# A change to a kernel

A Trainium2 kernel in Tile. Each change is traced through the code before it is run; then its result is given, and at the end why.

## The inputs

From the reference program:

~~~python
D_MODEL = 1024
BATCH = 1
SEQ = 512
DEPTH = 2
HEAD_DIM = 64
N_DIFF_HEADS = 6
DIFF_QK_DIM = HEAD_DIM // 2
N_GQA_HEADS = 6
N_GQA_KV_HEADS = 2
GQA_GROUP = N_GQA_HEADS // N_GQA_KV_HEADS
N_MEM_HEADS = 4
N_MEM = 256
GRID_W = 64
Q_BLOCK = 128
ROPE_THETA = 10000.0
NORM_EPS = 1e-6
DIFF_W = N_DIFF_HEADS * HEAD_DIM
GQA_W = N_GQA_HEADS * HEAD_DIM
GQA_KV_W = N_GQA_KV_HEADS * HEAD_DIM
MEM_W = N_MEM_HEADS * HEAD_DIM
D_MIX = DIFF_W + GQA_W + MEM_W
IN_SIZES = [DIFF_W, DIFF_W, DIFF_W, DIFF_W, GQA_W, GQA_KV_W, GQA_KV_W, GQA_W, MEM_W, MEM_W]
D_IN = sum(IN_SIZES)
IN_OFFSETS = [int(v) for v in np.cumsum(IN_SIZES)[:-1]]
N_MIXERS = 4
D_FF = 2816
EPS = 1e-6
S5_GROUP = 16
S5_GROUPS = D_MODEL // S5_GROUP
S5_STATE = 64
DT_MIN = 1e-3
DT_MAX = 1e-1
CONV_W = 31
GM_CHUNK = 128
GM_E = 2 * D_MODEL
GM_HEADS = 8
AT_HEADS = D_MODEL // HEAD_DIM
PATTERNS = ((128, 1), (512, 4), (2048, 16))
N_PATTERNS = len(PATTERNS)
BLOCK = 128
NUM_BUCKETS = 32
MAX_DISTANCE = 2048
def setup_inputs(seed=0):
    out = dict(first_inputs(seed))
    for name, value in second_inputs(seed + 1).items():
        if name != "x":
            out[name + "_2"] = value
    return out
def setup_inputs(seed=0):
    import zlib
    import numpy as np
    out = dict(_drawn_inputs(seed))
    spreads = {}
    factors = {'gqa_q_norm': 8.0,
     'gqa_k_norm': 8.0,
     'mem_norm': 8.0,
     's5_a_re_2': 200.0,
     's5_b_glu_2': 24.809,
     'cv_b_in_2': 8.0,
     'cv_dw_b_2': 6.848,
     'cv_ln_b_2': 8.0,
     'cv_b_out_2': 7.793,
     'diff_lambda': 4.411,
     'diff_subln': 8.0,
     's5_a_im_2': 38.928,
     's5_log_dt_2': 41.472,
     's5_b_re_2': 54.216,
     's5_b_im_2': 53.84,
     's5_c_re_2': 53.992,
     's5_c_im_2': 53.744}
    for name, (base, spread) in spreads.items():
        noise = np.random.default_rng([zlib.crc32(name.encode()), seed]).standard_normal(out[name].shape)
        drawn = base * np.exp(spread * noise) if base else spread * noise
        out[name] = __import__('jax').numpy.asarray(drawn.astype(out[name].dtype))
    for name, factor in factors.items():
        out[name] = (out[name] * factor).astype(out[name].dtype)
    return out
~~~

## The kernel

This version passes the check below. Parts that the changes do not touch are left out, as marked.

~~~python
import math
from contextlib import ExitStack
import concourse.bass as bass
import concourse.tile as tile
from concourse import mybir
from concourse.masks import make_identity
F32 = mybir.dt.float32
F32R = mybir.dt.float32r
I32 = mybir.dt.int32
AF = mybir.ActivationFunctionType
ALU = mybir.AluOpType
AX = mybir.AxisListType
P = 128
D = 1024
# ... lines 15 to 20 stand in the diff
    for l in range(2):
        for i in range(3):
            ent.append((("D", l, i), 8, 384))
        for i in range(2):
# ... lines 25 to 32 stand in the diff
        for s in range(2):
            if s == 1:
                if i == 0:
                    ent += [(("SI", h), 8, 512) for h in range(2)]
                    ent += [(("SG", h), 8, 256) for h in range(4)]
                    ent += [(("SO", h), 8, 512) for h in range(2)]
                else:
                    ent += [(("CI", f), 8, 256) for f in range(8)]
                    ent += [(("CO", h), 8, 512) for h in range(2)]
            for f in range(NF):
                ent.append((("U", i, s, f), 8, 256))
            for h in range(2):
                ent.append((("DN", i, s, h), NF, 512))
    plan, off = {}, 0
    for key, kt, n in ent:
# ... lines 48 to 54 left out
class Kern:
    def __init__(self, ctx, tc, aps):
        self.tc, self.nc, self.a = tc, tc.nc, aps
        nc = self.nc
        self.pool = ctx.enter_context(tc.tile_pool(name="sb", bufs=1))
        self.psp = ctx.enter_context(tc.tile_pool(name="ps", bufs=1, space=bass.MemoryType.PSUM))
        self.dram = ctx.enter_context(tc.tile_pool(name="dr", bufs=1, space=bass.MemoryType.DRAM))
        self.cnt = 0
        self.ident = self.sb([P, P], F32, "ident", 1)
        make_identity(nc, self.ident)
        self.mh = self.sb([P, 1], F32, "mh", 1)
        nc.gpsimd.memset(self.mh, -0.5)
        self.fold = self.sb([P, 64], F32, "fold", 1)
# ... lines 68 to 74 stand in the diff
    def sb(self, shape, dt, tag, bufs):
        return self.pool.tile(shape, dt, tag=tag, bufs=bufs, name=self.name())
    def u4(self, shape, dt=F32):
        return self.sb(shape, dt, "u4", 10)
    def u8(self, shape, dt=F32):
        return self.sb(shape, dt, "u8", 6)
    def s2(self, shape, dt=F32):
        return self.sb(shape, dt, "s2", 5)
# ... lines 83 to 91 stand in the diff
    def act(self, k):
        return (self.act0 if k < 4 else self.act1)[:, k % 4]
    def load(self, key):
        nc = self.nc
        kt, n, off = PLAN[key]
        for k0, nk in _groups(kt, n):
            c = nk * n
            o = off + P * k0 * n
            raw = self.sb([P, 1024], F32, "raw", 2)
            nc.sync.dma_start(out=raw[:, :c], in_=self.a["W"][o:o + P * c].rearrange("(p n) -> p n", n=c))
            h = self.sb([P, 1024], F32R, "w", 10)
            l = self.sb([P, 1024], F32R, "w", 10)
            nc.scalar.activation(h[:, :c], raw[:, :c], AF.Copy)
            nc.vector.tensor_tensor(out=l[:, :c], in0=raw[:, :c], in1=h[:, :c].bitcast(F32), op=ALU.subtract)
            for k in range(nk):
                yield h[:, k * n:(k + 1) * n], l[:, k * n:(k + 1) * n]
    def mm3(self, out, lhs, rhs, start, stop):
        mm = self.nc.tensor.matmul
        mm(out, lhs[0], rhs[0], start=start, stop=False)
        mm(out, lhs[0], rhs[1], start=False, stop=False)
        mm(out, lhs[1], rhs[0], start=False, stop=stop)
# ... lines 113 to 118 left out
    def atok(self, t):
        return [(self.act(k)[:, 0, t * P:(t + 1) * P], self.act(k)[:, 1, t * P:(t + 1) * P]) for k in range(8)]
# ... lines 121 to 137 left out
        nc.scalar.activation(xn, xt, AF.Square, accum_out=ss)
        r = self.rsq(ss, 1, D * EPS, 32.0)
        for hf in range(2):
# ... lines 141 to 143 left out
    def to_parts(self, src, dst):
        nc = self.nc
        tp = self.ps("tp", [P, 4, P])
        for i in range(4):
            nc.tensor.transpose(tp[:, i], src[:, i * P:(i + 1) * P], self.ident)
        self.splith(dst[:, :, 0], dst[:, :, 1], tp)
    def act_dest(self, t):
        def dest(k0):
            return (self.act0 if k0 == 0 else self.act1)[:, :, :, t * P:(t + 1) * P]
        return dest
    def chain(self, t, y0, ss0, ps1, gpost, mul, nxt, bias=None):
# ... lines 155 to 162 left out
        nc.scalar.activation(junk, src, AF.Square, accum_out=ss1)
# ... lines 164 to 172 left out
    def half0(self, ps, gpost, bias=None):
# ... lines 174 to 181 left out
        nc.scalar.activation(junk, src, AF.Square, accum_out=ss0)
# ... lines 183 to 185 left out
        g = self.sb([P, D], F32, "gb", 1)
        self.nc.sync.dma_start(out=g, in_=self.a["gv"][row:row + 1, :].partition_broadcast(P))
        return g
    def out_proj(self, key0, key1, lhs, gpost, mul, nxt, bias=None):
        ws = list(self.load(key0))
        ys = []
        for t in range(T):
# ... lines 193 to 195 left out
            ys.append(self.half0(ps, gpost, bias))
        ws = list(self.load(key1))
        for t in range(T):
            ps = self.pjav()
            for k in range(8):
                self.mm3(ps, lhs(k, t), ws[k], k == 0, k == 7)
            self.chain(t, *ys[t], ps, gpost, mul, nxt, bias)
    def ffn(self, i, s, nxt, hook=None):
        nc = self.nc
        gts = []
        pair = None
        def gate(f, ps):
            nonlocal pair
            if f not in (4, 5) and f < 12:
                gt = self.u4([P, 2, 512], F32R)
            else:
                if f % 2 == 0:
                    pair = self.u8([P, 2, 2, 512], F32R)
# ... lines 214 to 234 stand in the diff
                    hook(0)
# ... lines 236 to 260 stand in the diff
            w = next(gen)
            for t in range(T):
                self.mm3(acc[t], lhs(k, t), w, k == 0, False)
        ws = list(gen)
        for t in range(T):
            for k in range(n1, NF):
                self.mm3(acc[t], lhs(k, t), ws[k - n1], False, k == NF - 1)
            self.chain(t, *ys[t], acc[t], gpost, 16.0, nxt)
    def attn(self, l, nxt):
        nc = self.nc
        v, g, act, mm = nc.vector, nc.gpsimd, nc.scalar, nc.tensor.matmul
        lam0 = 0.8 - 0.6 * math.exp(-0.3 * l)
        par = self.sb([P, 792], F32, "par", 1)
        rt = par[:, 0:512].rearrange("p (t e) -> p t e", t=T)
        nc.sync.dma_start(out=rt, in_=self.a["rope"])
        hg = par[:, 512:704]
        nc.sync.dma_start(out=hg, in_=self.a["hg"][l:l + 1, :].partition_broadcast(P))
# ... lines 278 to 283 stand in the diff
            gcs = self.u4([P, T, 2, 2, 64])
            for t in range(T):
                for cs in range(2):
                    for qk in range(2):
                        tb = rt[:, t, 64 + 32 * cs:96 + 32 * cs].rearrange("p (a f) -> p a f", a=2)
                        g.tensor_tensor(
                            out=gcs[:, t, cs, qk].rearrange("p (a h f) -> p a h f", a=2, h=2),
                            in0=tb.unsqueeze(2).to_broadcast([P, 2, 2, 16]),
                            in1=hg[:, 64 + 64 * qk:128 + 64 * qk].rearrange("p (a h f) -> p a h f", a=2, h=2),
                            op=ALU.mult)
            S["gcs"] = gcs
        def roped(ab, rq):
            g.tensor_tensor(out=rq[:, :, 0], in0=ab[:, 0, :, 0], in1=ab[:, 1, :, 1], op=ALU.subtract)
            g.tensor_tensor(out=rq[:, :, 1], in0=ab[:, 0, :, 1], in1=ab[:, 1, :, 0], op=ALU.add)
        def turn(st, lo, n, dst, t):
            tp = self.ps("tp", [P, 4, P])
            for i in range(n):
                nc.tensor.transpose(tp[:, i], st[:, lo + i].bitcast(F32), self.ident)
            act.activation(dst[:, 0:n, t * P:(t + 1) * P], tp[:, 0:n], AF.Copy)
# ... lines 303 to 313 stand in the diff
            vS = self.u4([P, T, 2, P], F32R)
            S["D", ci] = qT, kT, vS
# ... lines 316 to 323 stand in the diff
                        o = 32 * cs + 16 * qk
                        v.tensor_tensor(
                            out=ab[:, cs, qk * P:qk * P + P].rearrange("p (g f) -> p g f", f=16),
                            in0=ps[:, qk * P:qk * P + P].rearrange("p (g f) -> p g f", f=16),
                            in1=rt[:, t, o:o + 16].unsqueeze(1).to_broadcast([P, 8, 16]), op=ALU.mult)
# ... lines 329 to 335 stand in the diff
                for qk in range(2):
                    s = rq[:, 4 * qk:4 * qk + 4]
                    if qk == 0:
                        w = st[:, 0:4].rearrange("p g (a c e) -> p g a c e", a=2, c=2)
                        h, lo = w[:, :, 0], w[:, :, 1]
                    else:
                        w = st[:, 4:8].rearrange("p g (c a e) -> p g c a e", a=2, c=2)
                        h, lo = w[:, :, :, 0], w[:, :, :, 1]
                    self.splith(h, lo, s.unsqueeze(2).to_broadcast([P, 4, 2, 32]))
# ... lines 345 to 353 stand in the diff
            vS = self.s2([P, T, P], F32R)
            S["G", ci] = qT, kT, vS
            gcs = S["gcs"]
# ... lines 357 to 364 stand in the diff
                act.activation(xn, ps[:, 0:256].rearrange("p (h e) -> p h e", h=4), AF.Copy)
                half_split(vS[:, t, 0:64], vS[:, t, 64:128], ps[:, 256:320])
                g.tensor_tensor(out=sq, in0=xn, in1=xn, op=ALU.mult)
# ... lines 368 to 374 stand in the diff
                ab = self.s2([P, 2, 4, 64])
                for cs in range(2):
                    v.tensor_tensor(out=ab[:, cs, 0:3], in0=xn[:, 0:3], in1=gcs[:, t, cs, 0].unsqueeze(1).to_broadcast([P, 3, 64]), op=ALU.mult)
# ... lines 378 to 384 stand in the diff
                            rq[:, 3].unsqueeze(1).to_broadcast([P, 2, 64]))
# ... lines 386 to 476 stand in the diff
            kind, ci, hd, t0 = u["id"]
            if kind != "D":
                return
            e, d, c = u["e"], u["d"], self.st(2)
# ... lines 481 to 483 left out
            g.tensor_copy(d1a[:, t0, 2 * ci + hd:2 * ci + hd + 1], d[:, 0:1])
        def unit_turn(u):
            kind, ci, hd, t0 = u["id"]
            e = u["e"]
            u["parts"] = []
            if kind == "M":
                for q in range(2):
                    tp = self.ps("tp", [P, 2, 2, P])
                    for i in range(2):
                        for kt in range(2):
                            nc.tensor.transpose(tp[:, i, kt], e[:, 2 * q + i, kt * P:(kt + 1) * P], self.ident)
# ... lines 495 to 497 left out
                    lo = ptl[:, ks, c].rearrange("p k (t c) -> p t k c", t=2)
# ... lines 499 to 501 left out
            for i in range(1 if kind == "D" else 2):
                c = slice((t0 + i) * P, (t0 + i + 1) * P)
                tp = self.ps("tp", [P, T, P])
# ... lines 505 to 511 left out
        def unit_av(u):
            kind, ci, hd, t0 = u["id"]
            if kind == "D" and t0 % 2 == 0:
                return
            vS = S["M"][2] if kind == "M" else S[kind, ci][2]
            head = kind, ci, hd
            if head not in S:
                S[head] = self.ps("av")
            acc = S[head]
            nk = 2 if kind == "M" else T
            for hf in ((0, 1) if kind == "M" else (t0 // 2,)):
                c = slice(hf * 256, hf * 256 + 256)
                for kt in range(nk):
                    vs = {"D": lambda: vS[:, kt, hd], "G": lambda: vS[:, kt], "M": lambda: vS[:, kt, hd]}[kind]()
                    kp = kt + 2 * (hd % 2) if kind == "M" else kt
                    mm(acc[:, c], vs, pth[:, kp, c], start=(kt == 0), stop=False)
                    mm(acc[:, c], vs, ptl[:, kp, c], start=False, stop=(kt == nk - 1))
            u["done"] = kind == "M" or t0 >= 2
        def unit_out(u):
            if not u.get("done"):
                return
            kind, ci, hd, t0 = u["id"]
            acc = S[kind, ci, hd]
            ot = self.s2([P, 512])
            act.activation(ot, acc, AF.Copy)
            o = self.ps("tp", [P, T, 64])
            for t in range(T):
                mm(o[:, t], ot[:, t * P:(t + 1) * P], self.fold, start=True, stop=True)
            mix = S["mix"]
            if kind != "D":
                col = 384 + (3 * ci + hd) * 64 if kind == "G" else 768 + hd * 64
# ... lines 543 to 549 stand in the diff
            act.activation(os[:, 0], o, AF.Copy)
            g.tensor_tensor(out=os[:, 1], in0=os[:, 0], in1=os[:, 0], op=ALU.mult)
            ss, q = self.st(T), self.st(T)
            g.tensor_tensor(out=q, in0=d1a[:, :, head], in1=d1a[:, :, head], op=ALU.mult)
            g.tensor_scalar(out=q, in0=q, scalar1=64 * EPS, scalar2=None, op0=ALU.mult)
            v.tensor_reduce(out=ss, in_=os[:, 1], axis=AX.X, op=ALU.add)
# ... lines 556 to 616 stand in the diff
        self.out_proj(("O", l, 0), ("O", l, 1), lambda k, t: self.atok(t)[k], gpost, 32.0, nxt)
    def round_(self, out, x, mul):
        m = 12582912.0
        self.nc.vector.tensor_scalar(out=out, in0=x, scalar1=mul, scalar2=m, op0=ALU.mult, op1=ALU.add)
# ... lines 621 to 623 left out
    def small(self, n):
        return self.sb([P, n], F32, f"sm{n}", 10)
    def exp_(self, out, x, n):
        nc = self.nc
        v = nc.vector
        y, k, p, a, b = (self.small(n) for _ in range(5))
# ... lines 630 to 641 left out
        for src, dst in ((a, i), (b, j)):
# ... lines 643 to 646 left out
    def sincos(self, cos, sin, y, n):
# ... lines 648 to 670 left out
        m, mm, od, ev = (self.small(n) for _ in range(4))
# ... lines 672 to 710 left out
    def s5_params(self):
        nc, v = self.nc, self.nc.vector
        self.mats = self.dram.tile([8, P, 2, 4, 512], F32, name="mats")
        prm = self.sb([P, 792], F32, "par", 1)
# ... lines 715 to 720 left out
        dt, mag, t0 = self.small(32), self.small(32), self.small(32)
# ... lines 722 to 763 left out
        for hf in range(2):
# ... lines 765 to 771 left out
        nci = self.sb([P, 32, 32], F32, "gb", 1)
        nc.gpsimd.tensor_scalar(out=nci, in0=cc[:, 1], scalar1=-1.0, scalar2=None, op0=ALU.mult)
        self.bb, self.cc, self.nci = bb, cc, nci
    def s5_batch(self, b):
# ... lines 776 to 789 left out
        for ri in range(2):
# ... lines 791 to 806 left out
        kp = self.ps("av", [P, 4, 32])
# ... lines 808 to 810 left out
        wv = self.u8([P, 4, 512])
        for ri in range(2):
            tp = self.ps("tp", [P, 4, P])
# ... lines 814 to 819 left out
        m2 = self.u4([P, 2, 2, 4, 64])
# ... lines 821 to 839 left out
    def s5(self, nxt):
# ... lines 841 to 844 left out
        def w_in(ch):
            ws = list(self.load(("SI", ch)))
            for t in range(T):
                ps = self.ps("pj")
                for k, a in enumerate(self.atok(t)):
                    self.mm3(ps, a, ws[k], k == 0, k == 7)
                for hf in range(2):
                    nc.scalar.activation(xs[2 * ch + hf][:, :, t], ps[:, hf * 256:hf * 256 + 256].rearrange("p (j h) -> p j h", h=32), AF.Copy)
                yield
        N = [dict() for _ in range(8)]
        def block(n):
            return xs[n // 2][:, 4 * (n % 2):4 * (n % 2) + 4]
        def enter(n):
            s = N[n]
            s["wv"] = wv = self.u8([P, 4, 512])
            nc.sync.dma_start(out=wv, in_=self.mats[n, :, 0])
            s["td"] = td = self.u8([P, 4, 512])
            nc.sync.dma_start(out=td, in_=self.mats[n, :, 1])
            x = block(n)
            tp = self.ps("tp", [P, 4, P])
            for j in range(4):
# ... lines 866 to 883 stand in the diff
                v.tensor_tensor_scan(out=r[:, ri], data0=td[:, 1], data1=m1[:, ri], initial=0.0, op0=ALU.mult, op1=ALU.add)
            s["r"], s["m1"], s["m2"] = r, m1, m2
        def rotate_back(n):
            s = N[n]
            r, m1, m2, wv = s["r"], s["m1"], s["m2"], s["wv"]
            cb = wv[:, 2].unsqueeze(1).to_broadcast([P, 2, 512])
            sb = wv[:, 3].unsqueeze(1).to_broadcast([P, 2, 512])
            v.tensor_tensor(out=m1, in0=r, in1=cb, op=ALU.mult)
            v.tensor_tensor(out=m2, in0=r, in1=sb, op=ALU.mult)
            s4 = r.rearrange("p r (j c) -> p r j c", j=4)
            a4 = m1.rearrange("p r (j c) -> p r j c", j=4)
            b4 = m2.rearrange("p r (j c) -> p r j c", j=4)
# ... lines 896 to 902 left out
            yp = self.ps("av")
# ... lines 904 to 912 left out
        def turned(n):
            gb = N[n]["gb"]
            tp = self.ps("tp", [P, 4, P])
# ... lines 916 to 919 left out
        for _ in w_in(0):
# ... lines 921 to 923 left out
        late = []
        for i in range(8 + len(stages) - 1):
# ... lines 926 to 935 left out
            if rest is None:
                for n in late:
                    turned(n)
                late = []
        zt = []
        for f2 in range(4):
            ws = list(self.load(("SG", f2)))
            z2 = self.u8([P, 2, 2, 512], F32R)
            for ff in range(2):
# ... lines 945 to 949 left out
                sg, gf = self.s2([P, 512]), self.s2([P, 512])
# ... lines 951 to 955 left out
            zt.append(z2)
# ... lines 957 to 959 left out
    def conv(self, nxt):
        nc, v, g = self.nc, self.nc.vector, self.nc.gpsimd
        par = self.sb([P, 792], F32, "par", 1)
        cp = par[:, 0:288].rearrange("p (f e) -> p f e", f=8)
        nc.sync.dma_start(out=cp, in_=self.a["cvp"])
        wh = self.sb([P, 8, 31], F32R, "cvh", 1)
        wl = par[:, 288:536].rearrange("p (f e) -> p f e", f=8)
        v.tensor_copy(wh, cp[:, :, 5:36])
        v.tensor_tensor(out=wl, in0=cp[:, :, 5:36], in1=wh.bitcast(F32), op=ALU.subtract)
        ones = self.sb([P, P], F32, "ones", 1)
        g.memset(ones, 1.0)
        npe = self.NTAP
        mean = None
# ... lines 973 to 990 stand in the diff
            dg = self.u8([P, 2, 8, P], F32R), self.u4([P, 2, npe - 8, P], F32R)
            for p, w in enumerate((wh.bitcast(F32), wl)):
                for d, a, n in ((dg[0], 0, 8), (dg[1], 8, npe - 8)):
                    g.tensor_tensor(out=d[:, p], in0=self.ident.unsqueeze(1).to_broadcast([P, n, P]),
                                    in1=w[:, f, a:a + n].unsqueeze(2).to_broadcast([P, n, P]), op=ALU.mult)
            pc = self.ps("pj")
            for i in range(npe):
                d = dg[0][:, :, i] if i < 8 else dg[1][:, :, i - 8]
                self.mm3(pc, (d[:, 0], d[:, 1]), (zz[:, 0, i:i + 512], zz[:, 1, i:i + 512]), i == 0, i == npe - 1)
            if f % 2 == 0:
                ca = self.u4([P, 2, 512])
            a = ca[:, f % 2]
            v.tensor_scalar(out=a, in0=z[:, npe:npe + 512], scalar1=cp[:, f, 5 + npe:6 + npe], scalar2=cp[:, f, 2:3], op0=ALU.mult, op1=ALU.add)
            for i in range(npe + 1, 31):
                v.scalar_tensor_tensor(out=a, in0=z[:, i:i + 512], scalar=cp[:, f, 5 + i:6 + i], in1=a, op0=ALU.mult, op1=ALU.add)
            v.tensor_tensor(out=a, in0=a, in1=pc, op=ALU.add)
            cs.append(a)
            if mean is None:
                mean = self.ps("av")
            nc.tensor.matmul(mean, ones, a, start=(f == 0), stop=(f == 7))
        var = self.ps("pj")
# ... lines 1012 to 1023 left out
        rs = self.ps("pj")
# ... lines 1025 to 1031 left out
        bias = self.gain(18)
# ... lines 1033 to 1090 left out
def _layout(np, a):
    from numpy import ascontiguousarray as cont
    W = np.empty(WSIZE, np.float32)
    def put(key, w):
        kt, n, off = PLAN[key]
        v = w.reshape(kt, P, n).transpose(1, 0, 2)
        for k0, nk in _groups(kt, n):
            o = off + P * k0 * n
            W[o:o + P * nk * n] = v[:, k0:k0 + nk].reshape(-1)
    for l in range(2):
        w = a["w_in"][l]
        dq, dk, dv, dg, gq, gk, gvv, gg, mq, mg = np.split(w, np.cumsum([384, 384, 384, 384, 384, 128, 128, 384, 256])[:9], axis=1)
        for i in range(3):
            c = slice(128 * i, 128 * i + 128)
            put(("D", l, i), np.concatenate([dq[:, c], dk[:, c], dv[:, c]], 1))
        for i in range(2):
            put(("G", l, i), np.concatenate([gq[:, 192 * i:192 * i + 192], gk[:, 64 * i:64 * i + 64], gvv[:, 64 * i:64 * i + 64]], 1))
# ... lines 1108 to 1115 stand in the diff
        for s in range(2):
            w1, w3, w2 = a["ffn_w1_2"][i, s], a["ffn_w3_2"][i, s], a["ffn_w2_2"][i, s]
            for f in range(NF):
                c = slice(P * f, P * f + P)
                put(("U", i, s, f), np.concatenate([w1[:, c], w3[:, c]], 1))
            for h in range(2):
                put(("DN", i, s, h), w2[:, 512 * h:512 * h + 512])
    si = a["s5_w_in_2"][0][:, perm]
    sg = a["s5_w_glu_2"][0][perm][:, perm]
    so = a["s5_w_out_2"][0][perm]
    for h in range(2):
        put(("SI", h), si[:, 512 * h:512 * h + 512])
        put(("SO", h), so[:, 512 * h:512 * h + 512])
        put(("CO", h), a["cv_w_out_2"][0][:, 512 * h:512 * h + 512])
    for h in range(4):
        put(("SG", h), sg[:, 256 * h:256 * h + 256])
    ci = a["cv_w_in_2"][0]
# ... lines 1133 to 1172 left out
def kernel(**inputs):
# ... lines 1174 to 1179 left out
    for name in _ORDER:
        v = arrays[name]
        given[f"in_{name}"] = v
        args.append(nc.dram_tensor(f"in_{name}", v.shape, mybir.dt.from_np(v.dtype), kind="ExternalInput").ap())
    args.append(nc.dram_tensor("out_0", (P, T * D), F32, kind="ExternalOutput").ap())
# ... lines 1185 to 1188 left out
~~~

## The check

Each version is built for the chip and then run in the instruction-level simulator with its race detector on. The run must end, and the outputs must be finite and agree with the reference within bounds. A version can fail by a data race, a semaphore race, a deadlock, NaN or inf, wrong values, a read of memory that it has not written, or a refusal by the build. The simulator fills memory that was never written with NaN and refuses most reads of bytes that still belong to an earlier tile. Tile gives a tile its slot at its first write; tiles of one tag take their slots in the order in which the code first writes them, while other ready work may be reordered; a deadlock over slots is found when the kernel is built. The race detector takes semaphore waits and drains, with what follows from them, as order. Queue order serves between TensorE's matmuls and transposes, except in the row-tile case below; on another engine it does not order a compute instruction's write after an earlier compute instruction's read, whatever the distance. It also counts as data races, when nothing orders them, two engines on one PSUM bank and 32-partition quadrant, reads included; two matmuls from different row tiles of one tiling mode into one bank and quadrant; and two Pool instructions in which different Q7 cores both read or both write the same 16 partitions, the cores being counted from each operand's start partition. A wait on an engine's compute instruction covers its earlier compute instructions. Most reads of SBUF or PSUM bytes last written under another tensor's name are refused, padding included.

## Change 1, to the kernel above

~~~diff
--- before.py
+++ after.py
@@ -15,6 +15,8 @@
 T = 4
 EPS = 1e-6
 NF = 22
+DEFAULT = {"after": [3], "order": "DDDGGM",
+           "fill": [["D1", 0, 1], ["T0", 0, 1], ["D2", 6, 1], ["T1", 6, 1], ["G0", 12, 1], ["G1", 12, 1], ["T2", 14, 1], ["KV", 18, 1], ["MQ", 20, 1], ["T3", 40, 1]]}
 ALL = ("a0", "a1", "f00", "s5", "f01", "f10", "cv", "f11")
 def _plan():
     ent = []
@@ -25,8 +27,8 @@
             ent.append((("G", l, i), 8, 320))
         ent.append((("MKV", l), 8, 512))
         ent.append((("MQ", l), 8, 256))
-        for i in range(2):
-            ent.append((("GT", l, i), 8, 512))
+        for i in range(4):
+            ent.append((("GT", l, i), 8, 256))
         for i in range(2):
             ent.append((("O", l, i), 8, 512))
     for i in range(2):
@@ -68,7 +70,7 @@
         nc.vector.tensor_tensor(out=self.fold, in0=self.ident[:, 0:64], in1=self.ident[:, 64:128], op=ALU.add)
         self.act0 = self.sb([P, 4, 2, 512], F32R, "act0", 1)
         self.act1 = self.sb([P, 4, 2, 512], F32R, "act1", 1)
-        self.flip = 0
+        self.flip = self.turn = 0
     def name(self):
         self.cnt += 1
         return f"t{self.cnt}"
@@ -83,9 +85,14 @@
     def st(self, n):
         return self.sb([P, n], F32, "st", 24)
     def ps(self, tag, shape=None):
-        bufs = {"big": 2, "pj": 1, "av": 1, "tp": 2}[tag]
-        shape = shape or ([P, 2, 512] if tag == "big" else [P, 512])
-        return self.psp.tile(shape, F32, tag=tag, bufs=bufs, name=self.name())
+        bufs = {"sc": 3, "s1": 1, "pj": 1, "av": 1, "tp": 2}[tag]
+        return self.psp.tile(shape or [P, 512], F32, tag=tag, bufs=bufs, name=self.name())
+    def pair(self):
+        self.turn ^= 1
+        return self.ps("sc"), self.ps("sc" if self.turn else "s1")
+    def pj2(self):
+        self.flip ^= 1
+        return self.ps("pj" if self.flip else "s1")
     def pjav(self):
         self.flip ^= 1
         return self.ps("pj" if self.flip else "av")
@@ -214,21 +221,21 @@
                 gt = pair[:, f % 2]
             sg = self.s2([P, 512])
             gg = self.s2([P, 512])
-            nc.scalar.activation(sg, ps[:, 0], AF.Silu)
-            nc.vector.tensor_tensor(out=gg, in0=sg, in1=ps[:, 1], op=ALU.mult)
+            nc.scalar.activation(sg, ps[0], AF.Silu)
+            nc.vector.tensor_tensor(out=gg, in0=sg, in1=ps[1], op=ALU.mult)
             self.splith(gt[:, 0], gt[:, 1], gg)
             gts.append(gt)
         for f0 in range(0, NF, 2):
             if f0 == 0:
                 ws = [list(self.load(("U", i, s, f))) for f in (0, 1)]
-                pss = [self.ps("big") for f in (0, 1)]
+                pss = [self.pair() for f in (0, 1)]
                 for hf in range(2):
                     c = slice(hf * 256, hf * 256 + 256)
                     for f in (0, 1):
                         for ab in range(2):
                             for k in range(8):
                                 w = [v[:, ab * P:ab * P + P] for v in ws[f][k]]
-                                self.mm3(pss[f][:, ab, c], w, (self.act(k)[:, 0, c], self.act(k)[:, 1, c]), k == 0, k == 7)
+                                self.mm3(pss[f][ab][:, c], w, (self.act(k)[:, 0, c], self.act(k)[:, 1, c]), k == 0, k == 7)
                 for f in (0, 1):
                     gate(f, pss[f])
                 if hook:
@@ -236,25 +243,23 @@
             else:
                 for f in (f0, f0 + 1):
                     ws = list(self.load(("U", i, s, f)))
-                    ps = self.ps("big")
+                    ps = self.pair()
                     for ab in range(2):
                         for k in range(8):
                             w = [v[:, ab * P:ab * P + P] for v in ws[k]]
-                            self.mm3(ps[:, ab], w, (self.act(k)[:, 0], self.act(k)[:, 1]), k == 0, k == 7)
+                            self.mm3(ps[ab], w, (self.act(k)[:, 0], self.act(k)[:, 1]), k == 0, k == 7)
                     gate(f, ps)
                     if hook:
                         hook(f - 1)
         gpost = self.gpost_tile(12 + 3 * i + 2 * s)
         def lhs(k, t):
             return [gts[k][:, p, t * P:(t + 1) * P] for p in range(2)]
-        bg = [self.ps("big"), self.ps("big")]
-        acc = [bg[t // 2][:, t % 2] for t in range(T)]
+        acc = [*self.pair(), *self.pair()]
         for k, w in enumerate(self.load(("DN", i, s, 0))):
             for t in range(T):
                 self.mm3(acc[t], lhs(k, t), w, k == 0, k == NF - 1)
         ys = [self.half0(acc[t], gpost) for t in range(T)]
-        b2 = self.ps("big")
-        acc = [self.ps("pj"), self.ps("av"), b2[:, 0], b2[:, 1]]
+        acc = [self.ps("pj"), self.ps("av"), *self.pair()]
         gen = self.load(("DN", i, s, 1))
         n1 = 14
         for k in range(n1):
@@ -278,6 +283,8 @@
         sub = par[:, 704:768]
         d1a = par[:, 768:792].rearrange("p (t h) -> p t h", t=T)
         S = {}
+        PRM = getattr(self, "PRM", None) or DEFAULT
+        AFTER = PRM["after"]
         def tables():
             g.tensor_scalar(out=sub, in0=hg[:, 0:64], scalar1=0.5 * (1.0 - lam0) * 8.0, scalar2=None, op0=ALU.mult)
             g.tensor_scalar(out=hg[:, 64:128], in0=hg[:, 64:128], scalar1=0.125, scalar2=None, op0=ALU.mult)
@@ -303,11 +310,11 @@
         def half_split(h, lo, src):
             act.activation(h, src, AF.Copy, scale=0.5)
             v.scalar_tensor_tensor(out=lo, in0=src, scalar=0.5, in1=h.bitcast(F32), op0=ALU.mult, op1=ALU.subtract)
-        def proj(ps, lhs, ws):
+        def proj(ps, lhs, ws, n):
             for k in range(8):
                 self.mm3(ps, lhs[k], ws[k], k == 0, k == 7)
                 if k == 3:
-                    yield
+                    yield 0
         def chunk_d(ci):
             qT = self.u8([P, 4, 512], F32R)
             kT = self.u8([P, 4, 512], F32R)
@@ -316,8 +323,8 @@
             ws = list(self.load(("D", l, ci)))
             late = None
             for t in range(T):
-                ps = self.ps("pj")
-                yield from proj(ps[:, 0:384], self.atok(t), ws)
+                ps = self.pj2()
+                yield from proj(ps[:, 0:384], self.atok(t), ws, 384)
                 ab = self.s2([P, 2, 256])
                 for cs in range(2):
                     for qk in range(2):
@@ -329,7 +336,7 @@
                 self.splith(vS[:, t, :, 0:64], vS[:, t, :, 64:128], ps[:, 256:384].rearrange("p (h e) -> p h e", h=2))
                 rq = self.s2([P, 8, 32])
                 roped(ab.rearrange("p c (g h f) -> p c g h f", h=2, f=16), rq.rearrange("p g (h f) -> p g h f", h=2))
-                yield
+                yield 1
                 if late:
                     late()
                 st = self.u4([P, 8, P], F32R)
@@ -345,9 +352,8 @@
                 def late(st=st, t=t):
                     turn(st, 0, 4, qT, t)
                     turn(st, 4, 4, kT, t)
-            yield
+            yield 1
             late()
-            yield
         def chunk_g(ci):
             qT = self.u8([P, 3, 512], F32R)
             kT = self.u4([P, 2, 512], F32R)
@@ -357,8 +363,8 @@
             ws = list(self.load(("G", l, ci)))
             late = None
             for t in range(T):
-                ps = self.ps("pj")
-                yield from proj(ps[:, 0:320], self.atok(t), ws)
+                ps = self.pj2()
+                yield from proj(ps[:, 0:320], self.atok(t), ws, 320)
                 sq = self.s2([P, 4, 64])
                 xn = self.s2([P, 4, 64])
                 q4 = xn
@@ -368,7 +374,7 @@
                 ss = self.st(4)
                 v.tensor_reduce(out=ss, in_=sq, axis=AX.X, op=ALU.add)
                 r = self.rsq(ss, 4, 64 * EPS, 8.0)
-                yield
+                yield 1
                 if late:
                     late()
                 v.tensor_tensor(out=xn, in0=q4, in1=r.unsqueeze(2).to_broadcast([P, 4, 64]), op=ALU.mult)
@@ -378,7 +384,6 @@
                     v.tensor_tensor(out=ab[:, cs, 3], in0=xn[:, 3], in1=gcs[:, t, cs, 1], op=ALU.mult)
                 rq = sq
                 roped(ab.rearrange("p c h (a x f) -> p c (h a) x f", a=2, x=2), rq.rearrange("p h (a x f) -> p (h a) x f", a=2, x=2))
-                yield
                 st = self.u4([P, 5, P], F32R)
                 self.splith(st[:, 0:3, 0:64], st[:, 0:3, 64:128], rq[:, 0:3])
                 self.splith(st[:, 3].rearrange("p (c e) -> p c e", c=2), st[:, 4].rearrange("p (c e) -> p c e", c=2),
@@ -386,91 +391,97 @@
                 def late(st=st, t=t):
                     turn(st, 0, 3, qT, t)
                     turn(st, 3, 2, kT, t)
-            yield
+            yield 1
             late()
-            yield
-        def chunk_mem():
+        def chunk_mkv():
             memT = [self.u8([P, 4, 2, 256], F32R) for _ in range(2)]
             gn = self.gain(4 + l)
             for m in range(2):
                 mt = self.u4([P, D])
                 nc.sync.dma_start(out=mt, in_=self.a["mem"][:, m * D:(m + 1) * D])
                 self.prenorm(mt, gn, lambda k0: memT[k0 // 4][:, :, :, m * P:(m + 1) * P], m)
-                yield
             kT = self.u8([P, 4, 2, 256], F32R)
             vS = self.u4([P, 2, 4, P], F32R)
             ws = list(self.load(("MKV", l)))
             for m in range(2):
-                ps = self.ps("pj")
-                yield from proj(ps, [[memT[k // 4][:, k % 4, p, m * P:(m + 1) * P] for p in range(2)] for k in range(8)], ws)
+                ps = self.pj2()
+                yield from proj(ps, [[memT[k // 4][:, k % 4, p, m * P:(m + 1) * P] for p in range(2)] for k in range(8)], ws, 512)
                 st = self.u4([P, 4, 2, P], F32R)
                 kv = ps[:, 0:256].rearrange("p (h e) -> p h e", h=4).unsqueeze(2).to_broadcast([P, 4, 2, 64])
                 self.splith(st[:, :, 0].rearrange("p h (c e) -> p h c e", c=2), st[:, :, 1].rearrange("p h (c e) -> p h c e", c=2), kv)
                 half_split(vS[:, m, :, 0:64], vS[:, m, :, 64:128], ps[:, 256:512].rearrange("p (h e) -> p h e", h=4))
-                yield
+                yield 1
                 s8 = st.rearrange("p h c e -> p (h c) e")
                 k8 = kT.rearrange("p h c n -> p (h c) n")
                 turn(s8, 0, 4, k8[:, 0:4], m)
                 turn(s8, 4, 4, k8[:, 4:8], m)
+            S["MKV"] = kT, vS
+        def chunk_mq():
             qT = self.u8([P, 4, 512], F32R)
-            S["M"] = qT, kT, vS
+            S["M"] = qT, *S["MKV"]
             ws = list(self.load(("MQ", l)))
             for t in range(T):
-                ps = self.ps("pj")
-                yield from proj(ps[:, 0:256], self.atok(t), ws)
+                ps = self.pj2()
+                yield from proj(ps[:, 0:256], self.atok(t), ws, 256)
                 st = self.s2([P, 4, P], F32R)
                 q4 = ps[:, 0:256].rearrange("p (h e) -> p h e", h=4)
                 act.activation(st[:, :, 0:64], q4, AF.Copy, scale=0.125)
                 v.scalar_tensor_tensor(out=st[:, :, 64:128], in0=q4, scalar=0.125, in1=st[:, :, 0:64].bitcast(F32), op0=ALU.mult, op1=ALU.subtract)
-                yield
+                yield 1
                 turn(st, 0, 4, qT, t)
-        def chunk_gate(gc):
-            ws = list(self.load(("GT", l, gc)))
-            for t in range(T):
-                ps = self.ps("pj")
-                yield from proj(ps, self.atok(t), ws)
+        def chunk_gate(q, after=False):
+            ws = list(self.load(("GT", l, q)))
+            for t in (0, 2):
+                ps = self.pj2()
+                for i in range(2):
+                    if i:
+                        yield 0
+                    for k in range(8):
+                        self.mm3(ps[:, 256 * i:256 * i + 256], self.atok(t + i)[k], ws[k], k == 0, k == 7)
                 th = self.s2([P, 512])
                 act.activation(th, ps, AF.Tanh, scale=0.5)
-                v.scalar_tensor_tensor(out=th, in0=th, scalar=1.0, in1=ps, op0=ALU.add, op1=ALU.mult)
-                mc = S["mix"][:, t, gc * 512:(gc + 1) * 512]
-                v.tensor_tensor(out=mc, in0=mc, in1=th, op=ALU.mult)
-                if gc == 1:
-                    yield
-                    for hf in range(2):
-                        self.to_parts(S["mix"][:, t, hf * 512:(hf + 1) * 512], self.act_dest(t)(hf * 4))
-                yield
+                mc = S["mix"][:, t:t + 2, q * 256:(q + 1) * 256]
+                two = "p (t c) -> p t c"
+                t3 = th.rearrange(two, t=2)
+                v.scalar_tensor_tensor(out=t3 if after else mc, in0=t3, scalar=1.0, in1=ps.rearrange(two, t=2), op0=ALU.add, op1=ALU.mult)
+                if after:
+                    v.tensor_tensor(out=mc, in0=mc, in1=t3, op=ALU.mult)
+                yield 1
         def exps(u):
             sc = u["sc"]
-            m = sc.shape[1]
-            u["e"] = e = self.u4(list(sc.shape))
+            m = 4 if u["id"][0] == "M" else 2
+            u["e"] = e = self.u4([P, m, 1024 // m])
             mx = self.st(m)
-            v.tensor_reduce(out=mx, in_=sc, axis=AX.X, op=ALU.max, negate=True)
-            for i in range(m):
-                act.activation(e[:, i], sc[:, i], AF.Exp, bias=mx[:, i:i + 1], accum_out=u["d"][:, i:i + 1])
+            for q in range(2):
+                w = m // 2
+                part = sc[q].rearrange("p (i k) -> p i k", i=w)
+                v.tensor_reduce(out=mx[:, q * w:q * w + w], in_=part, axis=AX.X, op=ALU.max, negate=True)
+                for i in range(q * w, q * w + w):
+                    act.activation(e[:, i], part[:, i - q * w], AF.Exp, bias=mx[:, i:i + 1], accum_out=u["d"][:, i:i + 1])
         def unit_scores(u):
             kind, ci, hd, t0 = u["id"]
             if kind == "D":
                 qT, kT, _ = S["D", ci]
-                sc = self.ps("big")
+                sc = self.ps("sc"), self.ps("sc")
                 for m in range(2):
-                    mm(sc[:, m], qT[:, 2 * hd + m, t0 * P:(t0 + 1) * P], kT[:, 2 * hd + m], start=True, stop=True)
+                    mm(sc[m], qT[:, 2 * hd + m, t0 * P:(t0 + 1) * P], kT[:, 2 * hd + m], start=True, stop=True)
                 u["d"] = self.st(2)
             elif kind == "G":
                 qT, kT, _ = S["G", ci]
-                sc = self.ps("big")
+                sc = self.ps("sc"), self.ps("sc")
                 for m in range(2):
                     t = t0 + m
                     for p in range(2):
-                        mm(sc[:, m], qT[:, hd, t * P:(t + 1) * P], kT[:, p], start=(p == 0), stop=(p == 1))
+                        mm(sc[m], qT[:, hd, t * P:(t + 1) * P], kT[:, p], start=(p == 0), stop=(p == 1))
                 if t0 == 0:
                     S["d", ci, hd] = self.st(T)
                 u["d"] = S["d", ci, hd][:, t0:t0 + 2]
             else:
                 qT, kT, _ = S["M"]
-                sc = self.ps("big", [P, T, 256])
+                sc = self.ps("sc"), self.ps("sc")
                 for t in range(T):
                     for p in range(2):
-                        mm(sc[:, t], qT[:, hd, t * P:(t + 1) * P], kT[:, hd, p], start=(p == 0), stop=(p == 1))
+                        mm(sc[t // 2][:, 256 * (t % 2):256 * (t % 2) + 256], qT[:, hd, t * P:(t + 1) * P], kT[:, hd, p], start=(p == 0), stop=(p == 1))
                 u["d"] = S["d", "M", hd] = self.st(T)
             u["sc"] = sc
         def unit_mix(u):
@@ -543,7 +554,11 @@
                 d = S["d", ci if kind == "G" else "M", hd]
                 r = self.st(T)
                 v.reciprocal(out=r, in_=d)
-                v.tensor_tensor(out=mix[:, :, col:col + 64], in0=o, in1=r.unsqueeze(2).to_broadcast([P, T, 64]), op=ALU.mult)
+                mh = mix[:, :, col:col + 64]
+                os = mh if col // 256 in AFTER else self.s2([P, T, 64])
+                v.tensor_tensor(out=os, in0=o, in1=r.unsqueeze(2).to_broadcast([P, T, 64]), op=ALU.mult)
+                if os is not mh:
+                    g.tensor_tensor(out=mh, in0=mh, in1=os, op=ALU.mult)
                 return
             head = 2 * ci + hd
             os = self.s2([P, 2, T, 64])
@@ -556,61 +571,105 @@
             g.tensor_tensor(out=q, in0=q, in1=ss, op=ALU.add)
             self.pow_(q, T)
             mh = mix[:, :, head * 64:head * 64 + 64]
-            g.tensor_tensor(out=mh, in0=os[:, 0], in1=q.unsqueeze(2).to_broadcast([P, T, 64]), op=ALU.mult)
-            g.tensor_tensor(out=mh, in0=mh, in1=sub.unsqueeze(1).to_broadcast([P, T, 64]), op=ALU.mult)
+            sb = sub.unsqueeze(1).to_broadcast([P, T, 64])
+            g.tensor_tensor(out=os[:, 0], in0=os[:, 0], in1=sb, op=ALU.mult)
+            qb = q.unsqueeze(2).to_broadcast([P, T, 64])
+            if head // 4 in AFTER:
+                g.tensor_tensor(out=mh, in0=os[:, 0], in1=qb, op=ALU.mult)
+            else:
+                g.tensor_tensor(out=os[:, 0], in0=os[:, 0], in1=qb, op=ALU.mult)
+                g.tensor_tensor(out=mh, in0=mh, in1=os[:, 0], op=ALU.mult)
         for _ in chunk_d(0):
             pass
         tables()
         S["mix"] = self.sb([P, T, D], F32, "x", 1)
         pth = self.u8([P, T, 512], F32R)
         ptl = self.u8([P, T, 512], F32R)
-        units = [dict(id=("D", ci, hd, t)) for ci in range(3) for hd in range(2) for t in range(T)]
-        units += [dict(id=("G", ci, hd, t)) for ci in range(2) for hd in range(3) for t in (0, 2)]
-        units += [dict(id=("M", 0, hd, 0)) for hd in range(4)]
+        units, count = [], {"D": 0, "G": 0, "M": 0}
+        for kind in PRM["order"]:
+            ci = count[kind]
+            count[kind] += 1
+            if kind == "D":
+                units += [dict(id=("D", ci, hd, t)) for hd in range(2) for t in range(T)]
+            elif kind == "G":
+                units += [dict(id=("G", ci, hd, t)) for hd in range(3) for t in (0, 2)]
+            else:
+                units += [dict(id=("M", 0, hd, 0)) for hd in range(4)]
         n = len(units)
-        fill = [(8, chunk_d(1)), (16, chunk_d(2)), (24, chunk_g(0)), (30, chunk_g(1)), (36, chunk_mem()), (n + 6, chunk_gate(0))]
-        def step(i):
-            nonlocal fill
-            k = 2
-            while fill and k > 0:
-                try:
-                    next(fill[0][1])
-                    k -= 1
-                except StopIteration:
-                    fill.pop(0)
+        def gate_of(u):
+            kind, ci, hd, t = u["id"]
+            return {"D": 2 * ci + hd, "G": 6 + 3 * ci + hd, "M": 12 + hd}[kind] // 4
+        chunks = {"D1": chunk_d(1), "D2": chunk_d(2), "G0": chunk_g(0), "G1": chunk_g(1), "KV": chunk_mkv(), "MQ": chunk_mq()}
+        first = lambda kind, ci: min(i for i in range(n) if units[i]["id"][:2] == (kind, ci))
+        due = {"D1": first("D", 1), "D2": first("D", 2), "G0": first("G", 0), "G1": first("G", 1), "KV": first("M", 0), "MQ": first("M", 0)}
+        start = {}
+        for q in range(4):
+            chunks[f"T{q}"] = chunk_gate(q, q in AFTER)
+            own = [i for i in range(n) if gate_of(units[i]) == q]
+            if q in AFTER:
+                due[f"T{q}"], start[f"T{q}"] = n + 10, max(own) + 3
+            else:
+                due[f"T{q}"] = min(own) + 4
+        fill = [dict(name=nm, at=max(at, start.get(nm, -1)), by=by, due=due[nm], gen=chunks[nm]) for nm, at, by in PRM["fill"]]
+        half = []
+        def advance(f, end):
+            for y in f["gen"]:
+                if y == end:
+                    return True
+            fill.remove(f)
+            return False
+        def ends():
+            while half:
+                f = half.pop(0)
+                if f in fill:
+                    advance(f, 1)
+        def starts(i):
+            for f in list(fill):
+                while f in fill and f["at"] <= i and f not in half:
+                    f["at"] += f["by"]
+                    if advance(f, 0):
+                        half.append(f)
         def need(i):
-            while fill and i < n and fill[0][0] <= i:
-                for _ in fill[0][1]:
-                    pass
-                fill.pop(0)
+            for f in list(fill):
+                if f["due"] <= i:
+                    if f["name"] == "MQ":
+                        for k in fill:
+                            if k["name"] == "KV":
+                                k["due"] = -1
+                                need(i)
+                    for _ in f["gen"]:
+                        pass
+                    fill.remove(f)
         unit_scores(units[0])
         unit_scores(units[1])
         exps(units[0])
-        for i in range(n + 2):
-            if i + 2 < n:
-                need(i + 2)
+        for i in range(n + 3):
+            need(i + 2)
             if i + 2 < n:
                 unit_scores(units[i + 2])
             if i + 1 < n:
                 exps(units[i + 1])
             if 0 <= i - 1 < n:
                 unit_low(units[i - 1])
-            first = i < n and units[i]["id"][0] == "M" and units[i]["id"][2] == 0
-            if first:
+            ends()
+            mem0 = i < n and units[i]["id"][0] == "M" and units[i]["id"][2] == 0
+            if mem0:
                 unit_av(units[i - 1])
             if i < n:
                 unit_mix(units[i])
                 unit_turn(units[i])
-            if 0 <= i - 1 < n and not first:
+            if 0 <= i - 1 < n and not mem0:
                 unit_av(units[i - 1])
             if 0 <= i - 2 < n:
                 unit_out(units[i - 2])
-            step(i)
-        for _, f in fill:
-            for _ in f:
+            starts(i)
+        ends()
+        for f in list(fill):
+            for _ in f["gen"]:
                 pass
-        for _ in chunk_gate(1):
-            pass
+        for t in range(T):
+            for hf in range(2):
+                self.to_parts(S["mix"][:, t, hf * 512:(hf + 1) * 512], self.act_dest(t)(hf * 4))
         self.x = self.sb([P, T, D], F32, "x", 1)
         nc.sync.dma_start(out=self.x, in_=self.xsrc)
         gpost = self.gpost_tile(2 + l)
@@ -866,18 +925,17 @@
                 nc.tensor.transpose(tp[:, j], x[:, j].rearrange("p t h -> p (t h)"), self.ident)
             s["u"] = u = self.s2([P, 4, P])
             nc.scalar.activation(u, tp, AF.Copy)
-            s["vv"] = vv = self.ps("big")
+            s["vv"] = vv = self.pair()
             for ri in range(2):
                 for j in range(4):
-                    nc.tensor.matmul(vv[:, ri, j * P:j * P + P], wv[:, ri, j * P:j * P + P], u[:, j], start=True, stop=True)
+                    nc.tensor.matmul(vv[ri][:, j * P:j * P + P], wv[:, ri, j * P:j * P + P], u[:, j], start=True, stop=True)
         def rotate(n):
             s = N[n]
             wv, td, vv = s["wv"], s["td"], s["vv"]
             m1, m2, r = self.u4([P, 2, 512]), self.u4([P, 2, 512]), self.u4([P, 2, 512])
-            cb = wv[:, 2].unsqueeze(1).to_broadcast([P, 2, 512])
-            sb = wv[:, 3].unsqueeze(1).to_broadcast([P, 2, 512])
-            v.tensor_tensor(out=m1, in0=vv, in1=cb, op=ALU.mult)
-            v.tensor_tensor(out=m2, in0=vv, in1=sb, op=ALU.mult)
+            for ri in range(2):
+                v.tensor_tensor(out=m1[:, ri], in0=vv[ri], in1=wv[:, 2], op=ALU.mult)
+                v.tensor_tensor(out=m2[:, ri], in0=vv[ri], in1=wv[:, 3], op=ALU.mult)
             g.tensor_tensor(out=m1[:, 0], in0=m1[:, 0], in1=m2[:, 1], op=ALU.add)
             v.tensor_tensor(out=m1[:, 1], in0=m1[:, 1], in1=m2[:, 0], op=ALU.subtract)
             for ri in (1, 0):
@@ -973,18 +1031,18 @@
         cs = []
         for f in range(8):
             ws = list(self.load(("CI", f)))
-            ps = self.ps("big")
+            ps = self.pair()
             halves = [slice(0, 256), slice(256, 512)] if f == 0 else [slice(0, 512)]
             for c in halves:
                 for ab in range(2):
                     for k in range(8):
                         w = [p[:, ab * P:ab * P + P] for p in ws[k]]
-                        self.mm3(ps[:, ab, c], w, (self.act(k)[:, 0, c], self.act(k)[:, 1, c]), k == 0, k == 7)
+                        self.mm3(ps[ab][:, c], w, (self.act(k)[:, 0, c], self.act(k)[:, 1, c]), k == 0, k == 7)
             sg = self.s2([P, 512])
-            nc.scalar.activation(sg, ps[:, 1], AF.Sigmoid, bias=cp[:, f, 1:2])
+            nc.scalar.activation(sg, ps[1], AF.Sigmoid, bias=cp[:, f, 1:2])
             z = self.u4([P, 542])
             g.memset(z[:, 0:30], 0.0)
-            v.scalar_tensor_tensor(out=z[:, 30:542].rearrange("p (c t) -> p t c", t=T), in0=ps[:, 0].rearrange("p (t c) -> p t c", t=T),
+            v.scalar_tensor_tensor(out=z[:, 30:542].rearrange("p (c t) -> p t c", t=T), in0=ps[0].rearrange("p (t c) -> p t c", t=T),
                                    scalar=cp[:, f, 0:1], in1=sg.rearrange("p (t c) -> p t c", t=T), op0=ALU.add, op1=ALU.mult)
             zz = self.u8([P, 2, 542], F32R)
             self.splith(zz[:, 0], zz[:, 1], z)
@@ -1108,8 +1166,9 @@
         put(("MKV", l), a["w_mem_kv"][l])
         put(("MQ", l), mq)
         gates = np.concatenate([dg, gg, mg], 1)
+        for i in range(4):
+            put(("GT", l, i), gates[:, 256 * i:256 * i + 256])
         for i in range(2):
-            put(("GT", l, i), gates[:, 512 * i:512 * i + 512])
             put(("O", l, i), a["w_out"][l][:, 512 * i:512 * i + 512])
     perm = np.arange(D).reshape(2, 32, 16).transpose(1, 0, 2).reshape(-1)
     for i in range(2):
~~~

### Trace

1. The diff, in order.
- `DEFAULT` adds a fill table: name, first iteration, stride.
- `GT` becomes four blocks of 256 columns, in the plan and in `_layout`.
- PSUM tag `big` (2 × 2 banks) becomes `sc` 3 and `s1` 1; `pair` and `pj2` pick from them.
- `ffn`, `s5` and `conv` use pairs of one-bank tiles.
- `attn`: chunks yield 0 or 1. `chunk_mem` splits into `chunk_mkv` and `chunk_mq`. `chunk_gate` may write `mix` before the heads do, and `exps`, `unit_scores` and `unit_out` follow.
- The driver becomes `advance`, `ends`, `starts` and `need`. SBUF tags keep their counts: u4 10, u8 6, s2 5.

2. PSUM total: 3 + 1 + 1 + 1 + 2 = 8 one-bank tiles, which fits the 8 banks the Trainium skill gives per partition.
`acc = [*self.pair(), *self.pair()]` flips `turn` twice, so it always takes 3 `sc` and 1 `s1`. Four live tiles have four slots. `[self.ps("pj"), self.ps("av"), *self.pair()]` needs at most two `sc`, which free once `half0` has read them. Space closes here.

3. In ffn at f0 = 0, does the second 256-column group hurt the first in one bank? Its start clears the bits of the whole bank, but the first group has already run k = 0..7, and only bits are cleared, not data. The gate halves `ps[:, 256 * i:256 * i + 256]` likewise run one after the other, each to its end. No sum is lost.

4. `rotate` in s5: `in0=vv[ri]` in PSUM, `in1=wv[:, 2]` in SBUF, both [P, 512]. There is one PSUM tensor input, on VectorE. The new Pool instructions multiply `mh` and `os`, both SBUF. These are legal.

5. Gate order. n = 24 + 12 + 4 = 40. T0 is due at 0 + 4 = 4, so `need(i + 2)` finishes it at i = 2. Head 0 finishes with unit 3, whose `unit_out` runs at i = 5. T1: due 20, finished by i = 18; head 4 goes out at i = 21. T2: due 32, finished by i = 30; unit 29 goes out at i = 31. T3 is in AFTER and starts at max(40, 39 + 3) = 42, after unit 39 goes out at i = 41. `mix` is written before each multiply.

6. Does MQ read `S["MKV"]` too early? KV starts at i = 18 and yields 0 in m = 0; `ends` at 19 gives 1; `starts(19)` gets halfway through m = 1; `ends` at 20 gives 1; `starts(20)` ends KV and sets the key. MQ has `at` 20 and stands after KV in `fill`. The key exists.

7. The sc ring. `unit_scores(units[1])` takes tiles 2 and 3, where tile 3 needs tile 0 back, read by `exps(units[0])` later in the code. That reduction runs on another engine and depends only on scores 0, so it can go ahead. Unit j owns sc tiles 2j and 2j + 1, and here the `exps` calls read and free them in that order, so in effect tile k needs tile k − 3 released. Hence scores(23), tiles 46 and 47, needs tile 43, the second of unit 21, so it needs `exps(21)`.

8. The u8 tag, 6 slots. D0 qT, kT; `pth`, `ptl`; D1 qT, kT written from i = 2: six. D2 starts at 6, and its `late` first writes qT and kT at i = 8; scores(7), the last reader of D0, was at i = 5. This closes. G0 and G1 start at 12 and first write their qT at i = 14; scores(15), the last reader of D1, was at i = 13. Live at i = 14: pth, ptl, D2 qT, D2 kT, G0 qT, G1 qT, again six.

9. KV starts at 18. The removed `yield` after each `self.prenorm(...)` means `starts(18)` runs both prenorms and half of the first projection. The prenorms write `memT[0]` and `memT[1]`, the seventh and eighth u8 tiles. Is anything released by then? D2's qT and kT are read by `unit_scores` through unit 23, which stands at i = 21. G0's qT is read through unit 29 (i = 27), G1's through unit 35; pth and ptl live to the end. So both memT tiles must wait for scores(23).

10. Can scores(23) be brought forward? By step 7 it needs `exps(21)`, which writes `u["e"] = e = self.u4(...)`. Code order of u4 first writes: at i = 19, `exps(20)` writes e(20); then `ends()` takes KV from its yield 0 to its yield 1, where `st = self.u4([P, 4, 2, P], F32R)` is written by `splith`, and then `vS`. At i = 20 comes `exps(21)` with e(21). Tiles of one tag are first written in code order, so e(21) follows KV's `st`.

11. KV's `st` is split from `ps`, the finished projection, whose stationary operands are `memT[k // 4][:, k % 4, p, ...]`. So: memT waits for D2's u8 slots; those wait for scores(23); that waits for `exps(21)` and e(21); e(21) waits behind KV's `st`; `st` waits for memT. The circle is closed.

12. Is there a way out? More u4 slots would not help, since the order of first writes binds, not the count. Reordering ready work does not help either: each link is a data dependency, a slot release or the order within one tag. The older driver took one chunk after another, two yields per iteration. D1 and D2 have 10 yields each and G0 and G1 14 each, so its memory chunk began near i = 24, after scores(23) at i = 21.

13. Another place: the mem `kT` turn at `starts(19)` also wants a u8 slot, but memT would be released once the m = 1 projection ends, without that turn. The two `to_parts` of m = 0 also hold both `tp` slots while memT is blocked, which stalls `unit_turn(19)` as well and tightens the same knot.

14. Weighing: banks, gate order, keys and operands hold. The slot circle around KV at 18 follows from fixed counts on every schedule and lies in the first attention layer. The forecast is that the build finds a deadlock over slots. The remaining doubt is whether an unprinted line alters a lifetime.

Verdict before the run: it deadlocks (chance of passing: 10 in 100).

### Result

The version deadlocked.

~~~text
DeadlockException: Deadlock detected!
Tile t792_4173 (needed by I-4174, InstDMACopy from kernel.py::280) is waiting for a slot of tag 'par' of pool 'sb' (bufs=1); all of that tag's slots are held by t39_214.
Tile t1471_7728 (needed by I-7729, InstDMACopy from kernel.py::194) is waiting for a slot of tag 'gb' of pool 'sb' (bufs=1); all of that tag's slots are held by t718_3769.
Tile t133_679 (needed by I-680, InstMatmult from kernel.py::117) is waiting for a slot of tag 's1' of pool 'ps' (bufs=1); all of that tag's slots are held by t120_564.
Tile t202_1056 (needed by I-1057, InstDMACopy from kernel.py::108) is waiting for a slot of tag 'raw' of pool 'sb' (bufs=2); all of that tag's slots are held by t117_558, t199_1050.
Tile t118_560 (needed by I-562, InstActivation from kernel.py::111) is waiting for a slot of tag 'w' of pool 'sb' (bufs=10); all of that tag's slots are held by t102_517, t103_518, t105_523, t106_524, t108_529, t109_530, t111_535, t112_536, t115_554, t116_555.
Tile t148_802 (needed by I-803, InstMatmult from kernel.py::117) is waiting for a slot of tag 'pj' of pool 'ps' (bufs=1); all of that tag's slots are held by t132_666.
Tile t150_816 (needed by I-818, InstMatmult from kernel.py::467) is waiting for a slot of tag 'sc' of pool 'ps' (bufs=3); all of that tag's slots are held by t135_731, t136_732, t149_815.
If the tiles on a line above must be live at the same time, raise bufs= for their tag or give some of them another tag.
  line 1244, in kernel: with tile.TileContext(nc, schedule_with_timeline_sim=True) as tc:
~~~

## Trying a fix

The message's `w` line lists ten holders: t102 to t112 are the eight of D1 (384 columns, two k per group, two tiles each); t115 and t116 are T0's first group. T0's second group, t118, finds none. `starts(0)` opens both: 8 + 4 > 10. T0's projection keeps t120 in `s1` and never reaches its `th`; D1's next `ab` follows that `th` in tag `s2`, so t132 keeps `pj`, and D1's last projection cannot free the weights. The `fill` table sets this off; no trace step counted `w`. D2 with T1 (12), G0 with G1 (likely 12) and KV beside MQ repeat it, and KV at 18 has the trace's u8 circle. A repair must space the starts, which the table alone decides; raising `w` costs 4 KiB per partition each.

~~~diff
--- before.py
+++ after.py
@@ -17,5 +17,5 @@
 NF = 22
 DEFAULT = {"after": [3], "order": "DDDGGM",
-           "fill": [["D1", 0, 1], ["T0", 0, 1], ["D2", 6, 1], ["T1", 6, 1], ["G0", 12, 1], ["G1", 12, 1], ["T2", 14, 1], ["KV", 18, 1], ["MQ", 20, 1], ["T3", 40, 1]]}
+           "fill": [["T0", 0, 1], ["D1", 2, 1], ["D2", 6, 1], ["T1", 11, 1], ["G0", 14, 1], ["G1", 19, 1], ["T2", 24, 1], ["KV", 27, 1], ["MQ", 30, 1], ["T3", 40, 1]]}
 ALL = ("a0", "a1", "f00", "s5", "f01", "f10", "cv", "f11")
 def _plan():
~~~

Each chunk now ends before the next loads, so `w` peaks at eight. `need` closes T0 at i = 2, D1 at 6 and MQ at 34, each in time. KV at 27 writes `memT` after scores(23) and `kT` at 28, after scores(29) at 27; u8 stays at six. The u4 and s2 counts stay within ten and five. The remaining risk is an unprinted line, such as the s5 stage order with the new pairs, or a value fault that the deadlock hid. Chance of passing: 80 in 100.

The patched version passed the check.

The pass confirms that the table cures the fault; it was not run on a chip. "KV beside MQ" is false: `starts(20)` ends KV before MQ loads. "w peaks at eight" holds in code order; a later load may fill free slots earlier. "the table alone decides" overlooks `starts`, another place to mend. Overlap between chunks is given up. KV's move was not tested alone; group sizes rest on left-out `_groups`.

## Why change 1 failed

First writes of one tag keep code order, and a slot stays held until its tile's last reader, so two chunks whose weights do not fit together can each wait for the other. The rule comes from the stated check and the message. Before the change `next(fill[0][1])` protected these lines: one chunk ran to its end before the next one's code, weights included.

On a chip. The build stops while the instructions are being ordered, so no program exists and nothing reaches a chip.

The trace in hindsight. The outcome was right, by a wrong cause. Step 14 decided it with "The slot circle around KV at 18"; the message shows the weights' tag exhausted from iteration 0, and has no `u8` line. No step counted `w`.

Step 7, "needs tile 43", is incomplete: by its own rule tiles 46 and 47 need 43 and 44, so `exps(22)` is wanted too.

Whether the u8 circle of steps 9 to 11 would also have bitten is not run: the patched version starts KV at 27, after scores(23), and mends both at once. Step 13's "two `to_parts`" rests on left-out lines. The failing result does not settle the gate order of step 5; the patched version passes with other start times.

To carry over. When a change lets two generators that each load a weight list run interleaved, add up the slots both lists hold at once in the shared tag, and check whether the release of one list waits on a tile whose first write stands, in a tag both share, behind a tile that needs the other list.
